# A change to a kernel

A Trainium2 kernel in raw Bass. Each change is traced through the code before it is run; then its result is given, and at the end why.

## The inputs

From the reference program:

~~~python
D_MODEL = 1024
BATCH = 1
SEQ = 512
DEPTH = 1
CHUNK = 64
N_MEM = 256
EPS = 1e-6
ROPE_THETA = 10000.0
NEG = -1e30
A_HEADS = 4
A_DK = 64
A_DV = 2 * A_DK
A_QK_W = A_HEADS * 2 * A_DK
A_WIDTH = A_HEADS * A_DV
Q_BLOCK = 128
B_HEADS = 8
B_DH = 64
B_WIDTH = B_HEADS * B_DH
B_LEFT_CHUNKS = 8
B_MAX_REL = 256
X_HEADS = 4
X_DH = D_MODEL // X_HEADS
D_FF = -(-(8 * D_MODEL) // (3 * 256)) * 256
OFF_QA = 0
OFF_KA = OFF_QA + A_QK_W
OFF_VA = OFF_KA + A_QK_W
OFF_QB = OFF_VA + A_WIDTH
OFF_KB = OFF_QB + B_WIDTH
OFF_VB = OFF_KB + B_WIDTH
OFF_GA = OFF_VB + B_WIDTH
OFF_GB = OFF_GA + D_MODEL
IN_COLS = OFF_GB + D_MODEL
GRID_W = 64
CTX_LEN = 256
D_HYENA = 512
D_GLA = D_MODEL - D_HYENA
GLA_HEADS = 4
GLA_DK = D_GLA // 2
GLA_DV = D_GLA
GLA_HEAD_DK = GLA_DK // GLA_HEADS
GLA_HEAD_DV = GLA_DV // GLA_HEADS
GATE_RANK = 16
GATE_NORMALIZER = 16.0
GLA_CHUNK = 64
SHORT_CONV = 3
FILTER_EMB = 33
FILTER_BANDS = (FILTER_EMB - 1) // 2
FILTER_HIDDEN = 64
FAST_DECAY_PCT = 0.3
def setup_inputs(seed=0):
    out = dict(first_inputs(seed))
    for name, value in second_inputs(seed + 1).items():
        if name != "x":
            out[name + "_2"] = value
    return out
def setup_inputs(seed=0):
    import zlib
    import numpy as np
    out = dict(_drawn_inputs(seed))
    spreads = {}
    factors = {'lam_k1': 3.595,
     'lam_q2': 3.807,
     'rel_bias': 8.0,
     'norm_cross_g': 8.0,
     'norm_mem_g': 6.595,
     'ctx_2': 3.68,
     'c_ctx_2': 4.791,
     'conv_b_2': 3.777,
     'gk_b_fwd_2': 8.0,
     'gk_w_bwd_2': 3.787,
     'gk_b_bwd_2': 8.0,
     'gla_norm_2': 8.0,
     'norm_ffn_g': 5.65,
     'norm_mlp_2': 3.799}
    for name, (base, spread) in spreads.items():
        noise = np.random.default_rng([zlib.crc32(name.encode()), seed]).standard_normal(out[name].shape)
        drawn = base * np.exp(spread * noise) if base else spread * noise
        out[name] = __import__('jax').numpy.asarray(drawn.astype(out[name].dtype))
    for name, factor in factors.items():
        out[name] = (out[name] * factor).astype(out[name].dtype)
    return out
~~~

## The kernel

This version passes the check below. Parts that the changes do not touch are left out, as marked.

~~~python
import collections
from contextlib import ExitStack
import concourse.bass as bass
import numpy as np
from concourse import mybir
ALU = mybir.AluOpType
ACT = mybir.ActivationFunctionType
AX = mybir.AxisListType
F32 = mybir.dt.float32
F32R = mybir.dt.float32r
P = 128
D = 1024
DT = D // P
S = 512
ST = S // P
MEM = 256
EPS = 1e-6
NEG = -1e30
CHUNK = 64
NCH = S // CHUNK
A_HEADS, A_DK = 4, 64
B_HEADS, B_DH = 8, 64
X_HEADS = 4
# ... lines 24 to 26 left out
LAM_INIT = 0.8 - 0.6
MAX_REL = 256
REL = 2 * MAX_REL + 1
# ... lines 30 to 46 left out
SLOTS = 3
SLAB_KT = 8
VEC_ROWS = [("norm_mix_g", 8), ("norm_cross_g", 8), ("norm_mem_g", 8), ("norm_ffn_g", 8),
# ... lines 50 to 53 left out
VEC_AT, _at = {}, 0
for _name, _n in VEC_ROWS:
    VEC_AT[_name] = _at
    _at += _n
VECS = _at
VEC_SPLIT = VEC_AT["b_ada_2"]
# ... lines 60 to 65 left out
        self.slot, self.turn = u % SLOTS, u // SLOTS
# ... lines 67 to 69 left out
        self.eng, self.sem, self.n = eng, sem, 0
# ... lines 71 to 75 left out
    def step(self, ins):
        self.mark(ins)
        self.settle()
def build(nc, t, out):
    ctx = ExitStack()
    with ctx:
        top = [16896]
        def place(name, shape, dt=F32, at=None):
            size = int(np.prod(shape[1:])) * 4
            if at is None:
                at = top[0]
                top[0] += (size + 31) // 32 * 32
            assert at + size <= 229344, (name, at + size)
            return nc.alloc_sbuf_tensor_at(name, shape, dt, offset=at)
        def sem(name):
            return ctx.enter_context(nc.semaphore(name))
        raw = [place(f"raw{i}", [P, SLAB_KT, P]) for i in range(SLOTS)]
        WH = [place(f"WH{i}", [P, SLAB_KT, P], F32R) for i in range(SLOTS)]
        WL = [place(f"WL{i}", [P, SLAB_KT, P], F32R) for i in range(SLOTS)]
        x_at = top[0]
        x = place("x", [P, DT, S])
        h_at = top[0]
        hH = place("hH", [P, DT, S], F32R)
        hL = place("hL", [P, DT, S], F32R)
        r_at = top[0]
        r = place("r", [P, S])
        acc = place("acc", [P, S])
        tmp = [place(f"tmp{i}", [P, S]) for i in range(4)]
# ... lines 104 to 110 stand in the diff
        mod = place("mod", [P, 48, 2])
        gain = place("gain", [P, 4, DT])
        lam_s = place("lam_s", [P, 8])
        tiny = place("tiny", [P, 16])
        warm = place("warm", [P, 1])
        tok_r = place("tok_r", [P, 12])
        head_r4 = place("head_r4", [P, G_HEADS, ST])
        nrm = place("nrm", [P, HT])
        gate_w = place("gate_w", [2 * RANK, 2, 256])
        Z = (top[0] + 511) // 512 * 512
        def z(name, kb, shape, dt=F32):
            return place(name, shape, dt, at=Z + int(kb * 1024))
        def hz(name, kb, shape, dt=F32):
# ... lines 124 to 131 left out
        tok = z("tok", 48, [P, ST, D])
        rope = z("rope", 64, [P, 2, S])
        vecload = z("vecload", 68, [P, 2, P])
        lam_parts = z("lam_parts", 70, [P, 4, A_DK])
# ... lines 136 to 142 stand in the diff
        attB = [z(f"attB{i}", kb, [P, ST, S]) for i, kb in enumerate((8, 32))]
        pB = [z(f"pB{i}", 96 + 2 * i, [P, S]) for i in range(4)]
        yaH = z("yaH", 80, [P, 4, S], F32R)
# ... lines 146 to 160 left out
        oH = z("oH", 0, [P, DT, S], F32R)
        oL = z("oL", 16, [P, DT, S], F32R)
# ... lines 163 to 231 left out
        ps = ctx.enter_context(nc.psum_tensor("ps", [P, 8, S], F32))
        def bank(i, n=S, m=P):
            return ps[0:m, i, 0:n]
        mod_dram = nc.dram_tensor("mod_rows_dram", (4, 6 * D), F32, kind="Internal")
        x_dram = nc.dram_tensor("x_kept_dram", (P, DT, S), F32, kind="Internal")
        bias_dram = nc.dram_tensor("bias_ext", (B_HEADS, 768), F32, kind="Internal")
# ... lines 238 to 303 left out
        at = {(un.stage.name, un.i): un for un in U_}
        outs, in_bank, made = 0, {}, collections.Counter()
        for un in U_:
# ... lines 307 to 312 left out
        def first_u(name):
            return at[name, 0].u
# ... lines 315 to 317 left out
        slab_in = [sem(f"slab_in{i}") for i in range(SLOTS)]
        high_done = sem("high_done")
        low_done = sem("low_done")
        unit_done = sem("unit_done")
# ... lines 322 to 343 stand in the diff
            sem(n) for n in ("y_ok", "silu_done", "mem_in", "own_v", "own_a", "mod_ok"))
        ctx_in, gla_in, filt_in = (sem(n) for n in ("ctx_in", "gla_in", "filt_in"))
        og_h, yc_ok, yc_h = (sem(n) for n in ("og_h", "yc_ok", "yc_h"))
        h_ok, y_high, head_n = sem("h_ok"), sem("y_high"), sem("head_n")
        mix_high, mem_high, sum_ok, mg_high, o_high, prod_ok, f_high, m_high = (
            sem(n) for n in ("mix_high", "mem_high", "sum_ok", "mg_high", "o_high", "prod_ok", "f_high", "m_high"))
        res_high = {n: sem("high_" + n) for n in ("out", "co")}
        res_sq = {n: sem("square_" + n) for n in ("out", "co", "dn2", "wo", "m2_3")}
        md_t, md_h, md_ok = (sem(n) for n in ("md_t", "md_h", "md_ok"))
        g_mm, g_y, g_ln, g_cum, g_ex, g_arg, g_qk, g_done = (
            sem("gla_" + n) for n in ("mm", "y", "ln", "cum", "ex", "arg", "qk", "done"))
        kend_mm, kend_kept, state_mm, state_ok, fb_mm, att_ok, o_mm, o_sq = (
            sem(n) for n in ("kend_mm", "kend_kept", "state_mm", "state_ok", "fb_mm", "att_ok", "o_mm", "o_sq"))
        gh_v, gh_r, gh_scaled, gh_turned, gh_y = (sem("gla_head_" + n) for n in ("v", "r", "scaled", "turned", "y"))
        f_mm, f_arg, f_sin, f_out = (sem("filt_" + n) for n in ("mm", "arg", "sin", "out"))
        ab_done, ab_sq, ab_h, ab_l, nsum_ok, nrm_mm, nrm_v, nrm_r = (
            sem(n) for n in ("ab_done", "ab_sq", "ab_h", "ab_l", "nsum_ok", "nrm_mm", "nrm_v", "nrm_r"))
# ... lines 361 to 369 left out
        def vcol(name, i=0):
            c = VEC_AT[name]
            return vec[:, c + i:c + i + 1]
# ... lines 373 to 389 left out
        O_STEP, HEAD_STEP, TURN_STEP = (14, 15, 17, 19), (16, 17, 19, 21), (17, 17, 18, 18)
        PAIR_STEP = [1 + FILL.index((at["uu", HT + k], None)) for k in range(HT)]
        def ended_at(s_):
# ... lines 393 to 416 stand in the diff
                        sp.wait_ge(low_done, un.u - (SLOTS - 1))
# ... lines 418 to 424 stand in the diff
            load(first_u("gate"), at["up", 3].u)
            sp.wait_ge(unit_done, first_u("up"))
            sp.dma_start(memtok[:], t["mem"][0].rearrange("(t p) d -> p t d", p=P)).then_inc(mem_in, 16)
            load(at["up", 3].u, at["cq", 3].u)
            sp.wait_ge(bank_free, first_out("cq"))
            sp.dma_start(ctxtok[:], t["ctx_2"][0].rearrange("(t p) d -> p t d", p=P)).then_inc(ctx_in, 16)
            load(at["cq", 3].u, first_u("kp"))
            sp.wait_ge(md_ok, 2 * DT)
            sp.dma_start(masks[:], t["k_square"][3:5].rearrange("k p c -> p k c")).then_inc(gla_in, 16)
            sp.dma_start(reset[:], t["k_reset"]).then_inc(gla_in, 16)
            load(first_u("kp"), len(U_))
            for tt in (2, 0, 3, 1):
                if tt < 2:
                    sp.wait_ge(fin_dve, tt + 1)
                else:
                    sp.wait_ge(fin_act, tt - 1)
                sp.dma_start(out[0][tt * P:(tt + 1) * P, :], final[:, tt, :]).then_inc(fin_out, 16)
            sp.wait_ge(fin_out, 64)
        @block.gpsimd
# ... lines 444 to 463 stand in the diff
                un = U_[u]
                act.wait_ge(slab_in[un.slot], un.turn * 16 + 16)
                if u >= SLOTS:
                    act.wait_ge(unit_done, u - SLOTS + 1)
                s_, n = un.stage, width(un.stage)
                act.activation(WH[un.slot][:, 0:s_.kt, 0:n], raw[un.slot][:, 0:s_.kt, 0:n],
                               ACT.Copy).then_inc(high_done, 1)
            def follow(name, after=None, lo=0):
                for i in range(lo, st[name].n):
                    high(at[name, i].u + SLOTS)
                    if after:
                        after(at[name, i])
# ... lines 476 to 488 stand in the diff
                root_table()
                act.wait_ge(stat_v, stat_no[name] + 1)
                act.activation(dst[:, 0:n], tmp[3][:, 0:n], ACT.Sqrt).then_inc(stat_r, 1)
            def squared(un, g=None, second=None):
# ... lines 493 to 495 left out
                    act.wait_ge(res[name], i - 1)
                act.activation(tmp[i % 2][:], x[:, i, :], ACT.Square).then_inc(res_sq[name], 1)
                if second:
# ... lines 499 to 519 stand in the diff
                    act.activation(dst[:, 0:tt, i * P:(i + 1) * P],
                                   bank(5 + (n0 + i) % 2, tt * P).rearrange("p (t c) -> p t c", c=P),
                                   ACT.Copy).then_inc(v_kept, 1)
                return one
            def values(name, dst, n0, tt=ST):
                one = keep_v(dst, n0, tt)
                for i in range(st[name].n):
                    high(at[name, i].u + SLOTS)
# ... lines 528 to 532 left out
            def exp_ab(g):
                kind, n = item(g)
                nk, k = (n % ST + 1) * P, 2 * (n % 4)
                act.wait_ge(maxed["ab"], g + 1)
                if kind == "a":
                    if n >= 4:
                        act.wait_ge(turned["ab"], g - 3)
                    for c in range(2):
                        ins = act.activation(pA[n % 4][:, c, 0:nk], bank(3 + 2 * (n % 2) + c, nk), ACT.Exp,
                                             bias=tiny[:, k + c:k + c + 1], scale=A_DK ** -0.5,
                                             accum_out=tiny[:, 8 + k + c:9 + k + c])
# ... lines 544 to 547 left out
            def keep_ab(m):
# ... lines 549 to 555 left out
                dst = (attA if kind == "a" else attB)[h % 2]
# ... lines 557 to 604 left out
            def exp_c(n):
# ... lines 606 to 609 left out
                act.activation(pC[n % 4][:], bank(3 + n % 3, MEM), ACT.Exp, bias=tiny[:, k:k + 1], scale=1.0 / 16,
                               accum_out=tiny[:, 8 + k:9 + k]).then_inc(exped["c"], 1)
# ... lines 612 to 756 left out
            def conv_middle(un):
# ... lines 758 to 763 left out
                dst = x0c[:, tile, :] if tile < 4 else wk[:, tile - 4, :] if tile < 8 else tmp[2 + tile % 2][:]
# ... lines 765 to 849 left out
            act.wait_ge(stat_v, stat_no["fin2"] + 1)
            act.activation(tiny[:, 0:4], tiny[:, 0:4], ACT.Sqrt).then_inc(tok_rr, 1)
            act.wait_ge(tok_rr, 3)
            for tt in (2, 3):
                act.activation(final[:, tt, :], final[:, tt, :], ACT.Identity, scale=tiny[:, tt:tt + 1]).then_inc(fin_act, 1)
        @block.tensor
        def _(pe):
            def prep_tile(src, tiles, n0, k):
                if k >= 2:
                    pe.wait_ge(x_c, n0 + k - 1)
# ... lines 860 to 868 stand in the diff
            def token_sums(src, c0):
                for tt in range(ST):
                    ins = pe.matmul(ps[:, 7, c0 + tt:c0 + tt + 1], src[:, tt * P:(tt + 1) * P], ones[:, 0:1],
                                    start=True, stop=True, skip_group_check=True)
                ins.then_inc(stat_sum, 1)
            def spread(b, c0):
                for tt in range(ST):
                    ins = pe.matmul(ps[:, b, tt * P:(tt + 1) * P], tok_r[:, c0 + tt:c0 + tt + 1].to_broadcast([P, P]),
                                    ident[:], start=True, stop=True, skip_group_check=True)
                ins.then_inc(rr_mm, 1)
            def unit(un, rh, rl, n=S, m=P, extra=None):
                pe.wait_ge(high_done, un.u + 1)
# ... lines 881 to 913 left out
            def opening(name, rh, rl, order, ready, group):
                first = [at[name, j] for j in range(group)]
                for un in first:
                    begin(un)
                for c, (value, q) in enumerate(order):
                    if value:
                        pe.wait_ge(ready, value)
                    for un in first:
                        piece(un, rh, rl, [q], c, un.stage.kt)
# ... lines 923 to 925 left out
            def tiles(n0=0, n=DT):
                return [(n0 + k + 1, k) for k in range(n)]
# ... lines 928 to 930 left out
            def turn_final(k):
                pe.wait_ge(fin_h, k + 1)
                if k >= 2:
                    pe.wait_ge(fin_c, k - 1)
# ... lines 935 to 961 stand in the diff
                    if i >= 3:
                        pe.wait_ge(roped, i - 2)
                    pe.matmul(bank(3 + (i - 1) % 2), swap[:], tmp[(i - 1) % 2][:], start=True, stop=True).then_inc(rot_done, 1)
# ... lines 965 to 980 left out
            def score_ab(g):
                kind, n = item(g)
                h, qt = n // ST, n % ST
                nk = (qt + 1) * P
# ... lines 985 to 1001 left out
            def turn_ab(m):
# ... lines 1003 to 1006 left out
                src = pA[n % 4][:, 0, :] if kind == "a" else pB[n % 4][:]
# ... lines 1008 to 1010 left out
            def weigh_ab(head):
                pe.wait_ge(kept["ab"], ST * (head + 1))
                if head < A_HEADS:
# ... lines 1014 to 1016 left out
                    v, c, rows, src = vA, slice(h * P, (h + 1) * P), slice(0, P), attA[h % 2]
                else:
# ... lines 1019 to 1021 left out
                    elif h % 2 == 0:
                        pe.wait_ge(out_b, h // 2)
                    v, c, rows, src = vB, slice(h * B_DH, (h + 1) * B_DH), slice(64 * (h % 2), 64 * (h % 2) + 64), attB[h % 2]
                for b in range(ST):
                    ins = pe.matmul(ps[rows, 2, b * P:S], v[:, b, c], src[:, b, b * P:S],
# ... lines 1027 to 1033 stand in the diff
                    pe.wait_ge(v_kept, 8)
                if g == A_ITEMS:
                    pe.wait_ge(bank_free, at["qkb", 7].out + 1)
                if g < AB:
                    score_ab(g)
                if g in HEAD_STEPS:
                    h = HEAD_STEPS.index(g)
# ... lines 1041 to 1054 left out
            for i in range(2 * DT):
                yh, yl = (ybH, ybL) if i % 2 else (yaH, yaL)
                if i == 0:
                    opening("up", yh, yl, tiles(0, 4), y_ok, 1)
                    continue
                if i == 1:
                    pe.wait_ge(y_ok, DT)
                    pe.wait_ge(mem_in, 16)
                unit(at["up", i], yh, yl)
# ... lines 1064 to 1070 stand in the diff
            stat("cross", res["out"], DT)
            units("mk", memH, memL, MEM, 3)
            values("mv", memH, memL, 8, MEM)
            def score_c(n):
                h, q = n // ST, slice(n % ST * P, (n % ST + 1) * P)
                if n >= 3:
                    pe.wait_ge(exped["c"], n - 2)
# ... lines 1078 to 1082 left out
                ins.then_inc(scored["c"], 1)
            def turn_c(m):
                pe.wait_ge(normed["c"], m + 1)
                if m:
                    pe.wait_ge(kept["c"], m)
                for b in range(2):
                    ins = pe.transpose(ps[:, 7, b * P:(b + 1) * P], pC[m % 4][:, b * P:(b + 1) * P], ident[:])
                ins.then_inc(turned["c"], 1)
# ... lines 1091 to 1097 stand in the diff
                        ins = pe.matmul(bank(b_), vc[:, b, c], pcT[h % 2][:, b, :], start=(b == 0), stop=(b == 1))
                ins.then_inc(pv_done["c"], 1)
            for i in range(3):
                unit(at["cq", i], hH, hL)
            pe.wait_ge(stat_v, stat_no["cross"] + 1)
            pe.wait_ge(v_kept, 16)
            co0, co1 = at["co", 0], at["co", 1]
            for s_ in range(C_ITEMS + 4):
                if s_ < C_ITEMS:
                    score_c(s_)
                un, part = cross_half(s_)
                if un:
# ... lines 1110 to 1122 stand in the diff
                m = s_ - 2
                if m >= ST and m % ST == 1:
# ... lines 1125 to 1133 stand in the diff
                if i < 2:
                    piece(un, oH, oL, (6, 7), 6, DT)
# ... lines 1136 to 1142 stand in the diff
                pe.wait_ge(low_done, un.u + 1)
                if i % 4 == 0 and i:
                    pe.wait_ge(row_kept, i // 4)
                for q in range(2):
                    for w in (WH, WL):
                        k = 2 * (i % 4) + q
                        ins = pe.matmul(bank(5, S, 4), cR[:, k, :], wide(w[un.slot])[:, q, :],
                                        start=(k == 0 and w is WH), stop=(k == DT - 1 and w is WL))
                ins.then_inc(unit_done, 1)
# ... lines 1152 to 1375 left out
            for tt in range(ST):
                ins = pe.matmul(ps[:, 7, tt:tt + 1], acc[:, tt * P:(tt + 1) * P], ones[:, 0:1], start=True, stop=True,
                                skip_group_check=True)
            ins.then_inc(stat_sum, 1)
        @block.vector
        def _(dve):
# ... lines 1382 to 1387 left out
            def stat(name, n=S, sum_bank=7):
                dve.wait_ge(stat_sum, stat_no[name] + 1)
                own.step(dve.tensor_scalar(tmp[3][:, 0:n], bank(sum_bank, n), 1.0 / D, EPS, ALU.mult, ALU.add))
                dve.reciprocal(tmp[3][:, 0:n], tmp[3][:, 0:n]).then_inc(stat_v, 1)
            def low(src, g, dh, dl):
# ... lines 1393 to 1431 stand in the diff
                    dve.wait_ge(unit_done, un.u + 1)
                    dve.tensor_tensor(tmp[i % 2][:], bank(un.bank), r[:], ALU.mult).then_inc(bank_free, 1)
                    taken(un)
                if i >= 1:
                    k = i - 1
                    dve.wait_ge(rot_done, k + 1)
                    own.mark(dve.tensor_tensor(tmp[2][:], bank(3 + k % 2), rope[:, 1, :], ALU.mult))
# ... lines 1439 to 1444 stand in the diff
                    dve.tensor_tensor(dst(un.i), bank(un.bank, n), rr[:, 0:n], ALU.mult).then_inc(bank_free, 1)
                return one
            def values(name, c0, rr=r, n=S):
                for i in range(st[name].n):
                    un = at[name, i]
                    dve.wait_ge(unit_done, un.u + 1)
# ... lines 1451 to 1454 left out
            dve.wait_ge(silu_c, 2)
            own.step(dve.tensor_scalar(cR[:, :, 0:2], cS[:], 1.0, None, ALU.mult))
            dve.tensor_tensor(cR[:, :, 2:4], cS[:], cR[:, :, 0:2].bitcast(F32), ALU.subtract).then_inc(cond_ok, 1)
# ... lines 1458 to 1461 left out
            def evict_ab(g):
                un, part = half_at(g)
                if part:
# ... lines 1465 to 1467 left out
                    if un.i == 0:
                        dve.wait_ge(pv_done["ab"], 3)
                    if un.i == 4:
                        dve.wait_ge(pv_done["ab"], 4)
                    gate_tile(un)
            def max_ab(g):
                kind, n = item(g)
                h, qt = n // ST, n % ST
                nk, k = (qt + 1) * P, 2 * (n % 4)
                dve.wait_ge(scored["ab"], g + 1)
                if kind == "a":
                    both = ps[:, 3 + 2 * (n % 2):5 + 2 * (n % 2), 0:nk]
                    own.step(dve.memset(both[0:CHUNK, :, nk - CHUNK:nk], NEG))
                    own.step(dve.tensor_reduce(tiny[:, k:k + 2], both, AX.X, ALU.max))
                    dve.tensor_scalar(tiny[:, k:k + 2], tiny[:, k:k + 2], -(A_DK ** -0.5), None, ALU.mult).then_inc(maxed["ab"], 1)
                else:
# ... lines 1484 to 1490 stand in the diff
            def norm_ab(g):
                kind, n = item(g)
                nk, k = (n % ST + 1) * P, 2 * (n % 4)
                dve.wait_ge(exped["ab"], g + 1)
                if kind == "a":
                    p1, p2 = pA[n % 4][:, 0, 0:nk], pA[n % 4][:, 1, 0:nk]
                    own.step(dve.reciprocal(tiny[:, 8 + k:10 + k], tiny[:, 8 + k:10 + k]))
                    own.step(dve.tensor_scalar(p2, p2, tiny[:, 9 + k:10 + k], lam_s[:, 7:8], ALU.mult, ALU.mult))
                    dve.scalar_tensor_tensor(p1, p1, tiny[:, 8 + k:9 + k], p2, ALU.mult, ALU.add).then_inc(normed["ab"], 1)
                else:
                    own.step(dve.reciprocal(tiny[:, 8 + k:9 + k], tiny[:, 8 + k:9 + k]))
                    p = pB[n % 4][:, 0:nk]
                    dve.tensor_scalar(p, p, tiny[:, 8 + k:9 + k], None, ALU.mult).then_inc(normed["ab"], 1)
            def keep_out(head):
                if head < A_HEADS:
                    dve.wait_ge(pv_done["ab"], head + 1)
# ... lines 1507 to 1512 left out
            def y_low(k):
                src, yh, yl = (qA, yaH, yaL) if k < 4 else (qB, ybH, ybL)
# ... lines 1515 to 1517 left out
            for g in range(STEPS):
# ... lines 1519 to 1528 left out
                if g in HEAD_STEPS:
# ... lines 1530 to 1532 left out
                    dve.reciprocal(tmp[h][:], tmp[h][:]).then_inc(head_v, 1)
                if 39 <= g < 43:
                    h = g - 39
                    dve.wait_ge(head_r, h + 1)
                    dve.scalar_tensor_tensor(qA[:, h, :], qA[:, h, :], vcol("subln_g"), tmp[h][:], ALU.mult, ALU.mult).then_inc(head_n, 1)
            dve.wait_ge(turned["ab"], AB)
# ... lines 1539 to 1545 left out
            def memory_tile(k):
                m = mem_t[k % 2][:]
                dve.wait_ge(x_sq, 8 + k + 1)
# ... lines 1549 to 1555 stand in the diff
                    un = at["up", 2 * k + j]
                    dve.wait_ge(unit_done, un.u + 1)
                    dve.wait_ge(sig_done, 2 * k + j + 1)
# ... lines 1559 to 1566 left out
                rest(both, mgH[:, k, :], mgL[:, k, :]).then_inc(res["up"], 1)
# ... lines 1568 to 1597 left out
            stat("mem", MEM, 6)
            dve.wait_ge(stat_r, 2)
            residual("out", g="norm_cross_g", done="out")
# ... lines 1601 to 1607 stand in the diff
            each("mk", one, 3)
            values("mv", 8, rm, MEM)
            dve.wait_ge(stat_r, stat_no["cross"] + 1)
            query_tile = times_r(lambda i: qc[:, i, :])
            def max_c(n):
                k = 2 * (n % 4)
                dve.wait_ge(scored["c"], n + 1)
                own.step(dve.tensor_reduce(tiny[:, k:k + 1], bank(3 + n % 3, MEM), AX.X, ALU.max))
                dve.tensor_scalar(tiny[:, k:k + 1], tiny[:, k:k + 1], -1.0 / 16, None, ALU.mult).then_inc(maxed["c"], 1)
            def norm_c(n):
                k, p = 2 * (n % 4), pC[n % 4][:]
                dve.wait_ge(exped["c"], n + 1)
                own.step(dve.reciprocal(tiny[:, 8 + k:9 + k], tiny[:, 8 + k:9 + k]))
                dve.tensor_scalar(p, p, tiny[:, 8 + k:9 + k], None, ALU.mult).then_inc(normed["c"], 1)
            def out_c(h):
                dve.wait_ge(pv_done["c"], h + 1)
# ... lines 1624 to 1631 stand in the diff
                    max_c(s_)
                un, part = cross_half(s_ - 1) if s_ else (None, 0)
# ... lines 1634 to 1643 left out
            dve.wait_ge(stat_r, stat_no["ctx"] + 1)
            stat("ffn")
            dve.wait_ge(stat_r, stat_no["ffn"] + 1)
# ... lines 1647 to 1826 left out
            def conv(un):
                tile, b3 = un.i, bank(un.bank).rearrange("p (r c) -> p r c", c=CHUNK)
                dst = x0c[:, tile, :] if tile < 4 else wk[:, tile - 4, :] if tile < 8 else tmp[2 + tile % 2][:]
# ... lines 1830 to 1996 left out
    tt, ff = np.arange(S), np.arange(S)
# ... lines 1998 to 2040 left out
    for i, (shape, dtype) in enumerate(_OUTS):
# ... lines 2042 to 2047 left out
~~~

## The check

Each version is built for the chip and then run in the instruction-level simulator with its race detector on. The run must end, and the outputs must be finite and agree with the reference within bounds. A version can fail by a data race, a semaphore race, a deadlock, NaN or inf, wrong values, a read of memory that it has not written, or a refusal by the build. The simulator fills memory that was never written with NaN and refuses most reads of bytes that still belong to an earlier tile.

## Change 1, to the kernel above

~~~diff
--- before.py
+++ after.py
@@ -104,7 +104,6 @@
         ident = place("ident", [P, P])
         ones = place("ones", [P, P])
         swap = place("swap", [P, P])
-        anti = place("anti", [P, P])
         vec = place("vec", [P, VECS])
         cS = place("cS", [P, DT, 2])
         cR = place("cR", [P, DT, 4], F32R)
@@ -136,7 +135,6 @@
         bias_t = z("bias_t", 80, [P, B_HEADS, S])
         rows = [z(f"rows{i}", kb, [4, S]) for i, kb in enumerate((93, 89))]
         mod_rows = hz("mod_rows", 0, [48, 4, P])
-        hankel = z("hankel", 0, [P, B_HEADS, S])
         rel_ext = z("rel_ext", 16, [B_HEADS, 768])
         attA = [z(f"attA{i}", 48 + 8 * i, [P, ST, S]) for i in range(2)]
         pA = [z(f"pA{i}", 64 + 4 * i, [P, 2, S]) for i in range(4)]
@@ -322,22 +320,24 @@
         bank_free = sem("bank_free")
         res = {n: sem("res_" + n) for n in
                ("up", "out", "co", "gu", "dn2", "wo", "m1", "m2_3")}
+        tok2_in = sem("tok2_in")
         tok_in, const_in, vec_in, tables_in, rel_in = (
             sem(n) for n in ("tok_in", "const_in", "vec_in", "tables_in", "rel_in"))
         vec_t, vec_ok, x_t, x_sq, x_c, x_acc, stat_sum, stat_v, stat_r = (
             sem(n) for n in ("vec_t", "vec_ok", "x_t", "x_sq", "x_c", "x_acc", "stat_sum",
                              "stat_v", "stat_r"))
         row_kept = sem("row_kept")
-        silu_c, rel_ok, rel_out, rel_back, rel_mm, bias_ok = (
-            sem(n) for n in ("silu_c", "rel_ok", "rel_out", "rel_back", "rel_mm", "bias_ok"))
+        silu_c, rel_ok, rel_out, rel_back, r_ok, bias_ok = (
+            sem(n) for n in ("silu_c", "rel_ok", "rel_out", "rel_back", "r_ok", "bias_ok"))
         rot_done, roped, v_turned, v_kept, sig_done = (
             sem(n) for n in ("rot_done", "roped", "v_turned", "v_kept", "sig_done"))
         cond_ok, mod_in, mod_mm, lam_exp, lam_ok = (
             sem(n) for n in ("cond_ok", "mod_in", "mod_mm", "lam_exp", "lam_ok"))
         row_out = [sem(f"row_out{i}") for i in range(2)]
-        scored, maxed, exped, normed, turned, kept, pv_done, pv_out = (
+        scored, maxed, exped, normed, turned, kept, pv_done = (
             {k: sem(f"{n}_{k}") for k in ("ab", "c")} for n in
-            ("scored", "maxed", "exped", "normed", "turned", "kept", "pv_done", "pv_out"))
+            ("scored", "maxed", "exped", "normed", "turned", "kept", "pv_done"))
+        pv_out = sem("pv_out")
         out_a, out_b = sem("out_a"), sem("out_b")
         head_sq, head_mm, head_v, head_r = (sem(n) for n in ("head_sq", "head_mm", "head_v", "head_r"))
         y_ok, silu_done, mem_in, own_v, own_a, mod_ok = (
@@ -393,24 +393,13 @@
             un, part = FILL[s_ - 1] if 0 < s_ <= len(FILL) else (None, 0)
             return un if part != 0 else None
         block = ctx.enter_context(nc.Block())
-        CONSTS_IN = 16 * 2 + 2
+        CONSTS_IN = 16 + 2
         @block.sync
         def _(sp):
             sp.dma_start(ident[:], t["k_square"][0]).then_inc(tok_in, 16)
-            sp.dma_start(tok[:], t["x"][0].rearrange("(t p) d -> p t d", p=P)).then_inc(tok_in, 16)
-            for k, dst in enumerate((swap, anti)):
-                sp.dma_start(dst[:], t["k_square"][1 + k]).then_inc(const_in, 16)
-            sp.dma_start(rel_ext[:, 0:REL], t["rel_bias"][0]).then_inc(rel_in, 16)
-            for name, n in VEC_ROWS:
-                c = VEC_AT[name]
-                side, c = (0, c) if c < VEC_SPLIT else (1, c - VEC_SPLIT)
-                src = t[name]
-                while len(src.shape) > 1:
-                    src = src.rearrange("a b -> (a b)") if len(src.shape) == 2 else src.rearrange("a b c -> (a b c)")
-                sp.dma_start(vecload[c:c + n, side, :], src.rearrange("(n p) -> n p", p=P)).then_inc(vec_in, 16)
-            sp.dma_start(rope[:], t["k_rope"].rearrange("a p s -> p a s")).then_inc(tables_in, 16)
-            for k, name in enumerate(("lam_q1", "lam_k1", "lam_q2", "lam_k2")):
-                sp.dma_start(lam_parts[:, k, :], t[name][0].partition_broadcast(P)).then_inc(tables_in, 16)
+            for e in range(2):
+                some = slice(e * D // 2, (e + 1) * D // 2)
+                sp.dma_start(tok[:, :, some], t["x"][0].rearrange("(t p) d -> p t d", p=P)[:, :, some]).then_inc((tok_in, tok2_in)[e], 16)
             def load(lo, hi):
                 for un in U_[lo:hi]:
                     if un.u >= SLOTS:
@@ -418,7 +407,13 @@
                     s_ = un.stage
                     dst = wide(raw[un.slot]) if s_.name == "ada" else raw[un.slot][:, 0:s_.kt, 0:width(s_)]
                     sp.dma_start(dst, s_.source(un.i)).then_inc(slab_in[un.slot], 16)
-            load(0, first_u("gate"))
+            load(0, SLOTS)
+            sp.dma_start(rel_ext[:, 0:REL], t["rel_bias"][0]).then_inc(rel_in, 16)
+            sp.dma_start(swap[:], t["k_square"][1]).then_inc(const_in, 16)
+            sp.dma_start(rope[:], t["k_rope"].rearrange("a p s -> p a s")).then_inc(tables_in, 16)
+            for k, name in enumerate(("lam_q1", "lam_k1", "lam_q2", "lam_k2")):
+                sp.dma_start(lam_parts[:, k, :], t[name][0].partition_broadcast(P)).then_inc(tables_in, 16)
+            load(SLOTS, first_u("gate"))
             sp.wait_ge(const_in, CONSTS_IN)
             for d, name in enumerate(("gk_w_fwd_2", "gk_w_bwd_2")):
                 sp.dma_start(gate_w[d * RANK:(d + 1) * RANK, d, :], t[name][0]).then_inc(gla_in, 16)
@@ -444,20 +439,27 @@
         def _(pool):
             pool.memset(ones[:], 1.0).then_inc(const_in, 1)
             pool.memset(gate_w[:], 0.0).then_inc(const_in, 1)
-            pool.wait_ge(rel_ok, 1)
-            pool.dma_start(bias_dram[:, :], rel_ext[:]).then_inc(rel_out, 16)
-            pool.wait_ge(rel_out, 16)
-            pool.dma_start(hankel[:], bass.AP(bias_dram, MAX_REL - P + 1, [[1, P], [768, B_HEADS], [1, S]])).then_inc(rel_back, 16)
             for un in U_:
                 s_, n = un.stage, width(un.stage)
                 pool.wait_ge(high_done, un.u + 1)
                 pool.tensor_tensor(WL[un.slot][:, 0:s_.kt, 0:n], raw[un.slot][:, 0:s_.kt, 0:n],
                                    WH[un.slot][:, 0:s_.kt, 0:n].bitcast(F32),
                                    ALU.subtract).then_inc(low_done, 1)
+                if un.u == SLOTS - 1:
+                    pool.wait_ge(rel_ok, 1)
+                    pool.dma_start(bias_dram[:, :], rel_ext[:]).then_inc(rel_out, 16)
+                    pool.wait_ge(rel_out, 16)
+                    pool.dma_start(bias_t[:], bass.AP(bias_dram, MAX_REL - P + 1, [[1, P], [768, B_HEADS], [1, S]])).then_inc(rel_back, 16)
         @block.scalar
         def _(act):
             own = Own(act, own_a)
-            act.wait_ge(const_in, CONSTS_IN)
+            for name, n in VEC_ROWS:
+                c = VEC_AT[name]
+                side, c = (0, c) if c < VEC_SPLIT else (1, c - VEC_SPLIT)
+                src = t[name]
+                while len(src.shape) > 1:
+                    src = src.rearrange("a b -> (a b)") if len(src.shape) == 2 else src.rearrange("a b c -> (a b c)")
+                act.dma_start(vecload[c:c + n, side, :], src.rearrange("(n p) -> n p", p=P)).then_inc(vec_in, 16)
             def high(u):
                 if u >= len(U_):
                     return
@@ -476,13 +478,10 @@
             def prep_tile(n, n0, k, dst, squares):
                 act.wait_ge(x_t, n0 + k + 1)
                 if k >= 2:
-                    act.wait_ge(x_acc, n0 + k - 1)
+                    act.wait_ge(x_acc, n0 - DT + k - 1)
                 act.activation(dst, bank(3 + k % 2, n), ACT.Copy).then_inc(x_c, 1)
                 act.wait_ge(x_c, n0 + k + 1)
                 act.activation(squares[k % 2][:, 0:n], dst, ACT.Square).then_inc(x_sq, 1)
-            def prep(tiles, n0, keep):
-                for k in range(DT):
-                    prep_tile(tiles * P, n0, k, keep[:, k, :], tmp[2:4])
             def root_table():
                 own.step(act.activation(warm[:], ones[:, 0:1], ACT.Sqrt))
             def stat(name, dst, n=S):
@@ -499,21 +498,33 @@
                     act.activation(tmp[2 + i % 2][:], x[:, i, :], ACT.Square, scale=vcol(second, i)).then_inc(res_sq[name], 1)
                 if g:
                     act.activation(hH[:, i, :], x[:, i, :], ACT.Identity, scale=vcol(g, i)).then_inc(res_high[name], 1)
-            prep(ST, 0, x)
+            def tok_square(e, tt):
+                act.activation(tmp[2 * e][:], tok[:, tt, e * S:(e + 1) * S], ACT.Square,
+                               accum_out=tok_r[:, 4 * e + tt:4 * e + tt + 1]).then_inc(x_sq, 1)
+                act.wait_ge(x_sq, ST * e + tt + 1)
+            act.wait_ge(tok_in, 32)
+            for tt in range(ST):
+                tok_square(0, tt)
             act.wait_ge(vec_ok, 1)
             for k in range(DT):
-                act.activation(hH[:, k, :], x[:, k, :], ACT.Identity, scale=vcol("norm_mix_g", k)).then_inc(mix_high, 1)
-            stat("x", r)
-            for u in range(SLOTS):
-                high(u)
-            for h in range(B_HEADS):
-                act.wait_ge(rel_mm, h + 1)
-                act.activation(bias_t[:, h, :], bank(5 + h % 2), ACT.Copy, scale=float(B_DH) ** 0.5).then_inc(bias_ok, 1)
+                act.wait_ge(x_t, k + 1)
+                act.activation(hH[:, k, :], bank(3 + k % 4), ACT.Identity, scale=vcol("norm_mix_g", k)).then_inc(mix_high, 1)
+                if k in (1, 2, 4):
+                    high((1, 2, 4).index(k))
+            act.wait_ge(tok2_in, 16)
+            for tt in range(ST):
+                tok_square(1, tt)
+            act.wait_ge(const_in, CONSTS_IN)
+            root_table()
+            act.wait_ge(stat_v, 1)
+            act.activation(tok_r[:, 0:4], tok_r[:, 0:4], ACT.Sqrt).then_inc(stat_r, 1)
+            act.wait_ge(stat_sum, 1)
+            act.activation(r[:], bank(7), ACT.Copy).then_inc(r_ok, 1)
+            follow("rope")
             act.activation(cS[:, :, 0], vec[:, VEC_AT["c_2"]:VEC_AT["c_2"] + DT], ACT.Silu).then_inc(silu_c, 1)
             act.activation(cS[:, :, 1], vec[:, VEC_AT["c_ctx_2"]:VEC_AT["c_ctx_2"] + DT], ACT.Silu).then_inc(silu_c, 1)
             act.wait_ge(lam_ok, 2)
             act.activation(lam_s[:, 2:4], lam_s[:, 0:2], ACT.Exp).then_inc(lam_exp, 1)
-            follow("rope")
             def keep_v(dst, n0, tt=ST):
                 def one(i):
                     act.wait_ge(v_turned, n0 + i + 1)
@@ -860,9 +871,6 @@
                 for i in range(tiles):
                     ins = pe.transpose(ps[:, 3 + k % 2, i * P:(i + 1) * P], src[:, i, k * P:(k + 1) * P], ident[:])
                 ins.then_inc(x_t, 1)
-            def prep(src, tiles, n0):
-                for k in range(DT):
-                    prep_tile(src, tiles, n0, k)
             def stat(name, ready, value, n=S):
                 pe.wait_ge(ready, value)
                 pe.matmul(bank(7, n), ones[:], acc[:, 0:n], start=True, stop=True).then_inc(stat_sum, 1)
@@ -935,27 +943,52 @@
                 for i in range(ST):
                     ins = pe.transpose(ps[:, 3 + k % 2, i * P:(i + 1) * P], tmp[2 + k % 2][:, i * P:(i + 1) * P], ident[:])
                 ins.then_inc(fin_t, 1)
+            def token_tile(k):
+                if k >= 4:
+                    pe.wait_ge(x_c, k - 3)
+                for i in range(ST):
+                    ins = pe.transpose(ps[:, 3 + k % 4, i * P:(i + 1) * P], tok[:, i, k * P:(k + 1) * P], ident[:])
+                ins.then_inc(x_t, 1)
+            def start_high(j, c):
+                un = at["rope", j]
+                if c == 0:
+                    pe.wait_ge(high_done, un.u + 1)
+                for e, a in enumerate((hH, hL)):
+                    pe.matmul(bank(un.bank), WH[un.slot][:, c, :], a[:, c, :], start=(c == 0 and e == 0), stop=False)
+            def start_low(j):
+                un = at["rope", j]
+                pe.wait_ge(low_done, un.u + 1)
+                for c in range(DT):
+                    ins = pe.matmul(bank(un.bank), WL[un.slot][:, c, :], hH[:, c, :], start=False, stop=(c == DT - 1))
+                ins.then_inc(unit_done, 1)
             pe.wait_ge(tok_in, 32)
-            prep(tok, ST, 0)
-            pe.wait_ge(const_in, CONSTS_IN)
+            for k in range(4):
+                token_tile(k)
             pe.wait_ge(vec_in, 16 * len(VEC_ROWS))
             pe.transpose(ps[:, 0, 0:VEC_SPLIT], vecload[0:VEC_SPLIT, 0, :], ident[0:VEC_SPLIT, 0:VEC_SPLIT])
             n = VECS - VEC_SPLIT
             pe.transpose(ps[:, 1, 0:n], vecload[0:n, 1, :], ident[0:n, 0:n]).then_inc(vec_t, 1)
-            stat("x", x_acc, DT)
-            pe.wait_ge(rel_back, 16)
-            for h in range(B_HEADS):
-                if h >= 2:
-                    pe.wait_ge(bias_ok, h - 1)
-                for b in range(ST):
-                    d = ST - 1 - b
-                    ins = pe.matmul(ps[:, 5 + h % 2, b * P:(b + 1) * P], hankel[:, h, d * P:(d + 1) * P],
-                                    anti[:], start=(b == 0), stop=True, skip_group_check=True)
-                ins.then_inc(rel_mm, 1)
+            pe.wait_ge(tok2_in, 16)
+            for c in range(DT + 2):
+                if c < DT:
+                    pe.wait_ge(h_ok, c + 1)
+                    start_high(0, c)
+                    start_high(1, c)
+                if c >= 2:
+                    start_high(2, c - 2)
+                if c < 4:
+                    token_tile(4 + c)
+            start_low(0)
+            pe.wait_ge(stat_r, 1)
+            for tt in range(ST):
+                ins = pe.matmul(ps[:, 7, tt * P:(tt + 1) * P], tok_r[:, tt:tt + 1].to_broadcast([P, P]), ident[:],
+                                start=True, stop=True, skip_group_check=True)
+            ins.then_inc(stat_sum, 1)
+            start_low(1)
+            start_low(2)
+            pe.wait_ge(const_in, CONSTS_IN)
             for i in range(9):
-                if i == 0:
-                    opening("rope", hH, hL, tiles(), h_ok, 2)
-                elif 1 < i < 8:
+                if 2 < i < 8:
                     unit(at["rope", i], hH, hL)
                 if i >= 1:
                     pe.wait_ge(bank_free, i)
@@ -1027,7 +1060,7 @@
                                     start=(b == 0), stop=True, skip_group_check=True)
                 ins.then_inc(pv_done["ab"], 1)
             pe.wait_ge(roped, 8)
-            pe.wait_ge(bias_ok, B_HEADS + 1)
+            pe.wait_ge(bias_ok, 1)
             pe.wait_ge(bank_free, first_out("qkb"))
             for g in range(STEPS):
                 if g == 1:
@@ -1064,7 +1097,7 @@
                 if i % 2:
                     prep_tile(memtok, 2, 8, i // 2)
             opening("out", mgH, mgL, tiles(), res["up"], 1)
-            pe.wait_ge(x_acc, 2 * DT)
+            pe.wait_ge(x_acc, DT)
             pe.matmul(bank(6, MEM), ones[:], mem_acc[:], start=True, stop=True).then_inc(stat_sum, 1)
             units("out", mgH, mgL, S, 1)
             units("mk", memH, memL, MEM, 0, 3)
@@ -1091,7 +1124,7 @@
             def weigh_c(h):
                 pe.wait_ge(kept["c"], ST * (h + 1))
                 if h:
-                    pe.wait_ge(pv_out["c"], 2 * h)
+                    pe.wait_ge(pv_out, 2 * h)
                 for j, b_ in enumerate((2, 6)):
                     c = slice((2 * h + j) * P, (2 * h + j + 1) * P)
                     for b in range(2):
@@ -1110,13 +1143,13 @@
                     half(un, part, hH, hL)
                 if s_ == 10:
                     begin(co0)
-                    pe.wait_ge(pv_out["c"], 2)
+                    pe.wait_ge(pv_out, 2)
                     piece(co0, oH, oL, (0, 1), 0, DT)
                 if s_ == 11:
                     begin(co1)
                     piece(co1, oH, oL, (0, 1), 0, DT)
                 if s_ in (14, 16):
-                    pe.wait_ge(pv_out["c"], 4)
+                    pe.wait_ge(pv_out, 4)
                     piece(co0 if s_ == 14 else co1, oH, oL, (2, 3), 2, DT)
                 if 0 <= s_ - 2 < C_ITEMS:
                     turn_c(s_ - 2)
@@ -1125,9 +1158,9 @@
                     weigh_c(m // ST - 1)
                 if s_ == 18:
                     for un in (co0, co1):
-                        pe.wait_ge(pv_out["c"], 6)
+                        pe.wait_ge(pv_out, 6)
                         piece(un, oH, oL, (4, 5), 4, DT)
-            pe.wait_ge(pv_out["c"], 2 * X_HEADS)
+            pe.wait_ge(pv_out, 2 * X_HEADS)
             pe.wait_ge(ctx_in, 16)
             for i in range(DT):
                 un = at["co", i]
@@ -1136,7 +1169,7 @@
                 else:
                     unit(un, oH, oL)
                 prep_tile(ctxtok, 2, 16, i)
-            pe.wait_ge(x_acc, 3 * DT)
+            pe.wait_ge(x_acc, 2 * DT)
             pe.matmul(bank(6, MEM), ones[:], ctx_acc[:], start=True, stop=True).then_inc(stat_sum, 1)
             def ada(i):
                 un = at["ada", i]
@@ -1393,39 +1426,30 @@
                 return dve.scalar_tensor_tensor(dl, src, g, dh.bitcast(F32), ALU.mult, ALU.subtract)
             def rest(src, dh, dl):
                 return dve.tensor_tensor(dl, src, dh.bitcast(F32), ALU.subtract)
-            def prep(tiles, n0):
-                n = tiles * P
-                own.step(dve.memset(acc[:], 0.0))
-                for k in range(DT):
-                    dve.wait_ge(x_sq, n0 + k + 1)
-                    dve.tensor_tensor(acc[:, 0:n], acc[:, 0:n], tmp[2 + k % 2][:, 0:n], ALU.add).then_inc(x_acc, 1)
-                    dve.wait_ge(x_acc, n0 + k + 1)
             def keep_final(k):
                 dve.wait_ge(fin_t, k + 1)
                 dve.tensor_copy(final[:, :, k * P:(k + 1) * P], bank(3 + k % 2).rearrange("p (t c) -> p t c", c=P)).then_inc(fin_c, 1)
-            dve.wait_ge(rel_in, 16)
-            dve.tensor_copy(rel_ext[:, REL:768], rel_ext[:, REL - 1:REL].to_broadcast([B_HEADS, 768 - REL])).then_inc(rel_ok, 1)
-            prep(ST, 0)
             dve.wait_ge(vec_t, 1)
             own.step(dve.tensor_copy(vec[:, 0:VEC_SPLIT], ps[:, 0, 0:VEC_SPLIT]))
             own.step(dve.tensor_copy(vec[:, VEC_SPLIT:VECS], ps[:, 1, 0:VECS - VEC_SPLIT]))
             dve.tensor_scalar(vcol("subln_g"), vcol("subln_g"), 1.0 - LAM_INIT, None, ALU.mult).then_inc(vec_ok, 1)
             dve.wait_ge(vec_ok, 1)
-            stat("x")
             for k in range(DT):
                 dve.wait_ge(mix_high, k + 1)
-                low(x[:, k, :], vcol("norm_mix_g", k), hH[:, k, :], hL[:, k, :]).then_inc(h_ok, 1)
-            dve.wait_ge(h_ok, DT)
+                low(bank(3 + k % 4), vcol("norm_mix_g", k), hH[:, k, :], hL[:, k, :]).then_inc(h_ok, 1)
+                dve.tensor_copy(x[:, k, :], bank(3 + k % 4)).then_inc(x_c, 1)
+            dve.wait_ge(x_sq, 2 * ST)
+            own.step(dve.tensor_tensor(tok_r[:, 0:4], tok_r[:, 0:4], tok_r[:, 4:8], ALU.add))
+            own.step(dve.tensor_scalar(tok_r[:, 0:4], tok_r[:, 0:4], 1.0 / D, EPS, ALU.mult, ALU.add))
+            dve.reciprocal(tok_r[:, 0:4], tok_r[:, 0:4]).then_inc(stat_v, 1)
+            dve.wait_ge(rel_in, 16)
+            own.step(dve.tensor_scalar(rel_ext[:, 0:REL], rel_ext[:, 0:REL], float(B_DH) ** 0.5, None, ALU.mult))
+            dve.tensor_copy(rel_ext[:, REL:768], rel_ext[:, REL - 1:REL].to_broadcast([B_HEADS, 768 - REL])).then_inc(rel_ok, 1)
             dve.wait_ge(tables_in, 80)
             for c in range(2):
                 own.step(dve.tensor_tensor(lam_parts[:, 2 * c, :], lam_parts[:, 2 * c, :], lam_parts[:, 2 * c + 1, :], ALU.mult))
                 dve.reduce_sum(lam_s[:, c:c + 1], lam_parts[:, 2 * c, :], AX.X).then_inc(lam_ok, 1)
-            dve.wait_ge(lam_exp, 1)
-            own.step(dve.tensor_tensor(lam_s[:, 6:7], lam_s[:, 3:4], lam_s[:, 2:3], ALU.subtract))
-            own.step(dve.tensor_scalar(lam_s[:, 7:8], lam_s[:, 6:7], -LAM_INIT, None, ALU.add))
-            dve.wait_ge(bias_ok, B_HEADS)
-            dve.memset(bias_t[0:CHUNK, :, S - CHUNK:S], NEG * float(B_DH) ** 0.5).then_inc(bias_ok, 1)
-            dve.wait_ge(stat_r, 1)
+            dve.wait_ge(r_ok, 1)
             for i in range(9):
                 if i < 8:
                     un = at["rope", i]
@@ -1439,6 +1463,11 @@
                     own.step(dve.tensor_tensor(tmp[3][:], tmp[k % 2][:], rope[:, 0, :], ALU.mult))
                     dve.tensor_tensor((qA if k < 4 else kA)[:, k % 4, :], tmp[2][:], tmp[3][:], ALU.add).then_inc(roped, 1)
                     dve.wait_ge(roped, k + 1)
+            dve.wait_ge(lam_exp, 1)
+            own.step(dve.tensor_tensor(lam_s[:, 6:7], lam_s[:, 3:4], lam_s[:, 2:3], ALU.subtract))
+            own.step(dve.tensor_scalar(lam_s[:, 7:8], lam_s[:, 6:7], -LAM_INIT, None, ALU.add))
+            dve.wait_ge(rel_back, 16)
+            dve.memset(bias_t[0:CHUNK, :, 0:CHUNK], NEG * float(B_DH) ** 0.5).then_inc(bias_ok, 1)
             def times_r(dst, rr=r, n=S):
                 def one(un):
                     dve.wait_ge(unit_done, un.u + 1)
@@ -1484,7 +1513,7 @@
                     if n >= 4:
                         dve.wait_ge(turned["ab"], g - 3)
                     own.step(dve.tensor_tensor_reduce(
-                        out=pB[n % 4][:, 0:nk], in0=bank(3 + n % 3, nk), in1=bias_t[:, h, S - nk:S],
+                        out=pB[n % 4][:, 0:nk], in0=bank(3 + n % 3, nk), in1=bias_t[:, h, 0:nk][:, ::-1],
                         scale=float(B_DH) ** -0.5, scalar=-3.0e38, op0=ALU.add, op1=ALU.max,
                         accum_out=tiny[:, k:k + 1]))
                     dve.tensor_scalar(tiny[:, k:k + 1], tiny[:, k:k + 1], -1.0, None, ALU.mult).then_inc(maxed["ab"], 1)
@@ -1549,7 +1578,7 @@
                 dve.wait_ge(mem_high, k + 1)
                 own.mark(low(m, vcol("norm_mem_g", k), memH[:, k, :], memL[:, k, :]))
                 dve.tensor_tensor(mem_acc[:], mem_acc[:], mem_sq[k % 2][:], ALU.add).then_inc(x_acc, 1)
-                dve.wait_ge(x_acc, 8 + k + 1)
+                dve.wait_ge(x_acc, k + 1)
             own.step(dve.memset(mem_acc[:], 0.0))
             for k in range(DT):
                 for j in range(2):
@@ -1601,7 +1630,7 @@
             def context_tile(k):
                 dve.wait_ge(x_sq, 16 + k + 1)
                 dve.tensor_tensor(ctx_acc[:], ctx_acc[:], ctx_sq[k % 2][:], ALU.add).then_inc(x_acc, 1)
-                dve.wait_ge(x_acc, 16 + k + 1)
+                dve.wait_ge(x_acc, DT + k + 1)
             one = times_r(lambda i: kc[:, i, :], rm, MEM)
             each("mk", one, 0, 3)
             stat("cross")
@@ -1624,8 +1653,8 @@
                 dve.wait_ge(o_high, h + 1)
                 for j, b_ in enumerate((2, 6)):
                     c = 2 * h + j
-                    rest(bank(b_), oH[:, c, :], oL[:, c, :]).then_inc(pv_out["c"], 1)
-                dve.wait_ge(pv_out["c"], 2 * h + 2)
+                    rest(bank(b_), oH[:, c, :], oL[:, c, :]).then_inc(pv_out, 1)
+                dve.wait_ge(pv_out, 2 * h + 2)
             each("cq", query_tile, 0, 3)
             for s_ in range(C_ITEMS + 1):
                 if s_ < C_ITEMS:
~~~

### Trace

1. Hunks in order.
   - `anti` and `hankel` go.
   - `tok2_in` and `r_ok` arrive, `rel_mm` goes, and `pv_out` becomes one semaphore.
   - `CONSTS_IN` becomes 18.
   - SP loads `tok` in two column halves, then three slabs, then the tables.
   - Pool sends `rel_ext` through `bias_dram` straight into `bias_t` after its third low.
   - ACT issues the vector DMAs, squares token rows into `tok_r[:, 0:8]`, writes `hH` from banks 3 to 6, makes highs 0 to 2, and copies bank 7 to `r`.
   - PE gains `token_tile`, `start_high` and `start_low`, and spreads `tok_r` over bank 7.
   - The `x_acc` thresholds drop by 8 and the `bias_ok` wait becomes 1.
   - DVE loses `prep`, builds `hL` and `x` from PSUM, scales `rel_ext`, and masks `bias_t[0:64, :, 0:64]`.
   - `max_ab` reads `bias_t` reversed.

2. Does the reversed bias equal the old one? The old matmul with the antidiagonal gave `bias_t[m, s] = ext[640 + m - s]`. Reading `S - nk:S` makes column j `ext[128 + m + nk - j]`. The new DMA gives `bias_t[m, c] = ext[129 + m + c]` (256-128+1 = 129). With c = nk-1-j that is `ext[128 + m + nk - j]`, which is equal. The largest index is 129+127+511 = 767, inside 768. The factor 8 moved to DVE's `float(B_DH) ** 0.5`, applied before the tail copy, with `own.step` between them. The mask on columns 0:64 lands on j = nk-64..nk-1, the old place. A step of -1 is an ordinary element step; the Trainium skill's VectorE page admits ±1 even in its 2x mode. Whether the slice notation is accepted is a builder matter that the printed lines do not show.

3. Who orders `bias_t`? Pool waits `rel_ok` 1, writes DRAM, waits `rel_out` 16, then fills `bias_t`. DVE waits `rel_back` 16, does the memset and increments `bias_ok`. PE waits for 1 before scoring, and DVE's read follows `scored`. Complete chain.

4. Could `rel_ext` (Z+16 KiB, 3072 bytes) be overwritten while its DMA reads it? DVE now runs the rope loop, writing `qA` and `kA`, before `rel_back`. Their places are in left-out lines, so an overlap cannot be excluded there. Everything DVE makes after the rope loop is behind `rel_back`.

5. Start-up of the token halves. `tok_in` reaches 32 with `ident` plus columns 0 to 511. `token_tile(0..3)` reads columns 0 to 511, `tok_square(0, tt)` the same half. Tiles 4 to 7 follow `tok2_in` 16, and so does `tok_square(1, ...)`. No tile reads an unloaded half.

6. Banks 3 to 6. `token_tile(4)` reuses bank 3 after `x_c` 1. DVE increments that on its copy of tile 0, after `low` read the bank, and DVE itself waited `mix_high` 1, so ACT's read is finished. Tile 7 waits `x_c` 4 for bank 6. ACT meanwhile reads bank k+1 while DVE reads bank k: different banks. No collision.

7. Is there a deadlock in the opening? `start_high(0, 0)` needs `h_ok` 1 and `high_done` 1; `start_high(1, 0)` needs `high_done` 2. ACT makes highs 0 and 1 after k = 1 and 2, which need `x_t` 2 and 3, already given by the first four tiles. Then c = 0 issues `token_tile(4)`, giving `x_t` 5. `start_high(2, 0)` comes at c = 2 and needs `high_done` 3, made after k = 4, which needs that `x_t` 5. At c = 3 `token_tile(7)` gives `x_t` 8. At c = 9 the last is `start_high(2, 7)`, with `h_ok` 8 long passed. `vec_ok` depends on `vec_t`, which depends on DMAs that ACT issues first. It runs through.

8. Are the three open groups in separate banks? Rope units 0, 1 and 2 accumulate at once, without `bank_free` waits. The bank assignment is in left-out lines; three distinct banks outside 3 to 7 are needed. Attention keeps 3 to 6 for scores and 2 for `weigh_ab`, which is consistent with 0, 1, 2 for rope but does not prove it. The vector transposes in banks 0 and 1 are read by DVE before its first `h_ok`, so `start_high` follows those reads. Each group has one `start=True` and adds WH·hH, WH·hL and WL·hH, closing with `stop` at c = 7.

9. Statistics. ACT gives `x_sq` 8 in all. DVE waits `2 * ST` = 8, adds the halves, scales, takes reciprocals and gives `stat_v` 1. ACT takes the root and gives `stat_r` 1. PE's broadcast weight times `ident` puts `tok_r[n, tt]` on every partition of column n, giving `stat_sum` 1. ACT copies to `r`, and DVE waits `r_ok`. Each count is one, as the old "x" statistic gave, so later `stat_no + 1` waits stand. The four starts in bank 7 touch disjoint columns and accumulate nothing.

10. Does another wait lose its increments? `x_acc` lost 8, and all printed thresholds drop by 8: ACT `n0 - DT + k - 1`, PE 8 and 16, DVE `k + 1` and `DT + k + 1`. `x_c` and `x_t` still total 8, so memory tiles start at 9. `const_in` is 16 + 2 = 18. `tables_in` is 5 × 16 = 80. No printed line still uses `pv_out["c"]` or `rel_mm`.

11. The moved lambda chain: ACT does `Exp` after `follow("rope")`. That needs units up to rope 7 finished, which need DVE's `bank_free`. DVE's rope loop now precedes its `lam_exp` wait, so no cycle arises. Pool pauses at u = 2 for `rel_ok`, which needs `x_sq` 8 and `rel_in`, and neither needs low 3. `start_low(2)` needs `low_done` 3, issued before that pause. Sound.

12. Reuse of other buffers. `tok_square` rewrites `tmp[2 * e]` with an `x_sq` wait between writes. DVE's first `tmp[0]` write follows `r_ok`. `x` is now written by DVE; the memory tiles' `x_c` 9 and `x_sq` waits come after all eight writes and before the residual reads `x`. `acc` is no longer cleared here, and the printed old use was only for "x"; later sums needed their own reset because `acc` held x's sum.

13. Operand rules. `low` and `tensor_tensor_reduce` each take one PSUM tensor input, as the PSUM page demands. GpSimd touches no PSUM, and ACT and SP are the two HWDGE issuers. Legal.

14. Weighing: no printed line yields a fault. The riskiest new access is the third open rope group beside token tiles, with the reuse of bank 3 closed by `pe.wait_ge(x_c, k - 3)`. Left open are the hidden rope banks, the places of `qA`/`kA`, and the reverse slice. The forecast is a pass.

Verdict before the run: it passes the check (chance of passing: 82 in 100).

### Result

The version passed the check. It also gave the right result on a Trainium2 chip.

## Why change 1 passed

A near version failed with a semaphore race:

~~~text
SemaphoreRace: PE (I-3837) waits for semaphore $115 tok_in >= 32, which can be met by SP (I-244) (incremented it to 16), SP (I-245) (incremented it to 32) and also by SP (I-245) (incremented it to 32), SP (I-246) (incremented it to 48): on hardware the wait may pass after either.
~~~

From that version to this one (the hunks that bear on the fault; 6 others are left out):

~~~diff
--- before.py
+++ after.py
@@ -321,4 +321,5 @@
         res = {n: sem("res_" + n) for n in
                ("up", "out", "co", "gu", "dn2", "wo", "m1", "m2_3")}
+        tok2_in = sem("tok2_in")
         tok_in, const_in, vec_in, tables_in, rel_in = (
             sem(n) for n in ("tok_in", "const_in", "vec_in", "tables_in", "rel_in"))
@@ -398,5 +400,5 @@
             for e in range(2):
                 some = slice(e * D // 2, (e + 1) * D // 2)
-                sp.dma_start(tok[:, :, some], t["x"][0].rearrange("(t p) d -> p t d", p=P)[:, :, some]).then_inc(tok_in, 16)
+                sp.dma_start(tok[:, :, some], t["x"][0].rearrange("(t p) d -> p t d", p=P)[:, :, some]).then_inc((tok_in, tok2_in)[e], 16)
             def load(lo, hi):
                 for un in U_[lo:hi]:
@@ -510,5 +512,5 @@
                 if k in (1, 2, 4):
                     high((1, 2, 4).index(k))
-            act.wait_ge(tok_in, 48)
+            act.wait_ge(tok2_in, 16)
             for tt in range(ST):
                 tok_square(1, tt)
@@ -967,5 +969,5 @@
             n = VECS - VEC_SPLIT
             pe.transpose(ps[:, 1, 0:n], vecload[0:n, 1, :], ident[0:n, 0:n]).then_inc(vec_t, 1)
-            pe.wait_ge(tok_in, 48)
+            pe.wait_ge(tok2_in, 16)
             for c in range(DT + 2):
                 if c < DT:
~~~

The start-up could most easily break at the wait for the first half of the tokens. SP issues `ident` and the two column halves of `tok` back to back, with nothing between them. PE then runs `pe.wait_ge(tok_in, 32)` and transposes tiles that need `ident` and columns 0 to 511 only.

The line that keeps this right is `.then_inc((tok_in, tok2_in)[e], 16)`. It leaves `tok_in` with exactly two increments, 32 in all, so 32 can only mean that both transfers landed. The second half has its own `tok2_in`, awaited at 16 by ACT and PE.

The near version put all three on `tok_in`, with waits at 32 and 48. Its message shows the result: PE's wait for 32 can be met by I-244 and I-245, or by I-245 and I-246. These are likely `ident`, the first half and the second half. The DMA page gives the rule: a DMA's engines finish independently, and two DMAs in flight on one semaphore can fill a count before the earlier one has landed. PE could then transpose with an `ident` or first half not fully there.

Making `pv_out` one semaphore removes only its "ab" member; the counts stay the same.

The trace in hindsight. The forecast was right. Step 5 decided it: it counts `ident` plus the first half to 32 and gives the second half to `tok2_in`. It does not say why a shared semaphore would fail.

Step 12 is false in saying of `acc` that "the printed old use was only for "x"": `stat` on PE still multiplies `acc[:, 0:n]`, and so does the final token sum, so printed uses remain. Step 4's last sentence is too wide: DVE's two `lam_s` writes come after the rope loop and before `dve.wait_ge(rel_back, 16)`. They are harmless, because `lam_s` is placed below `Z` and `rel_ext` above it.

Step 8's rope banks, step 4's places of `qA` and `kA`, and step 12's later resets rested on left-out lines; step 2 left the reversed slice open. The pass settles these for the check, and the chip's right result supports it.

To carry over. When one DMA is split in two and a consumer waits for the first part alone, check that the awaited semaphore has no further DMA whose increment is ordered neither after the wait nor after the increments that the wait counts; a later part without such an order needs its own semaphore.
